# A change to a kernel

A Trainium2 kernel in raw Bass. Each change is traced through the code before it is run; then its result is given, and at the end why.

## The inputs

From the reference program:

~~~python
D_MODEL = 1024
BATCH = 1
SEQ = 256
DEPTH = 1
DEC_BATCH = 8
DEC_SEQ = 16
PAST_LEN = 128
CHUNK = 64
MIX_WIDTH = D_MODEL
HEAD_DIM = 64
ATTN_WIDTH = MIX_WIDTH // 2
ATTN_HEADS = ATTN_WIDTH // HEAD_DIM
CONV_DIM = MIX_WIDTH - ATTN_WIDTH
CONV_GROUPS = CONV_DIM // HEAD_DIM
CONV_K = 3
PROJ_COLS = 3 * ATTN_WIDTH + ATTN_HEADS + 3 * CONV_DIM
Q_BLOCK = 128
N_GROUPS = 4
EXPERTS_PER_GROUP = 8
TOP_K_IN_GROUP = 2
D_EXPERT = 256
RMS_EPS = 1e-6
FORGET_BIAS_INIT = 3.0
kernel_name = "hybrid_fox_shortconv_hiermoe_stream_step"
_drawn_inputs = setup_inputs
def setup_inputs(seed: int = 0) -> dict:
    key = jax.random.key(seed)
    ks = jax.random.split(key, 20)
    nrm = jax.random.normal
    f32 = jnp.float32
    return {
        "x_prompt": nrm(ks[0], (BATCH, SEQ, D_MODEL), f32),
        "x_sample": nrm(ks[1], (DEC_BATCH, DEC_SEQ, D_MODEL), f32),
        "cache_k": nrm(ks[2], (DEPTH, DEC_BATCH, PAST_LEN, ATTN_HEADS, HEAD_DIM), f32),
        "cache_v": nrm(ks[3], (DEPTH, DEC_BATCH, PAST_LEN, ATTN_HEADS, HEAD_DIM), f32),
        "cache_logf": jax.nn.log_sigmoid(FORGET_BIAS_INIT + nrm(ks[4], (DEPTH, DEC_BATCH, PAST_LEN, ATTN_HEADS), f32)),
        "state_conv": nrm(ks[5], (DEPTH, DEC_BATCH, CONV_K - 1, CONV_DIM), f32),
        "norm_mix_g": 1.0 + 0.02 * nrm(ks[6], (DEPTH, D_MODEL), f32),
        "w_in": nrm(ks[7], (DEPTH, D_MODEL, PROJ_COLS), f32) * D_MODEL ** -0.5,
        "b_forget": FORGET_BIAS_INIT + 0.5 * nrm(ks[8], (DEPTH, ATTN_HEADS), f32),
        "conv_w": nrm(ks[9], (DEPTH, CONV_K, CONV_DIM), f32) * CONV_K ** -0.5,
        "norm_attn_g": 1.0 + 0.02 * nrm(ks[10], (DEPTH, ATTN_WIDTH), f32),
        "norm_conv_g": 1.0 + 0.02 * nrm(ks[11], (DEPTH, CONV_DIM), f32),
        "w_out": nrm(ks[12], (DEPTH, MIX_WIDTH, D_MODEL), f32) * MIX_WIDTH ** -0.5,
        "norm_ffn_g": 1.0 + 0.02 * nrm(ks[13], (DEPTH, D_MODEL), f32),
        "w_router_group": nrm(ks[14], (DEPTH, D_MODEL, N_GROUPS), f32) * D_MODEL ** -0.5,
        "b_router_group": 0.01 * nrm(ks[15], (DEPTH, N_GROUPS), f32),
        "w_router_expert": nrm(ks[16], (DEPTH, N_GROUPS, D_MODEL, EXPERTS_PER_GROUP), f32) * D_MODEL ** -0.5,
        "b_router_expert": 0.01 * nrm(ks[17], (DEPTH, N_GROUPS, EXPERTS_PER_GROUP), f32),
        "w_expert_gate_up": nrm(ks[18], (DEPTH, N_GROUPS, EXPERTS_PER_GROUP, D_MODEL, 2 * D_EXPERT), f32) * D_MODEL ** -0.5,
        "w_expert_down": nrm(ks[19], (DEPTH, N_GROUPS, EXPERTS_PER_GROUP, D_EXPERT, D_MODEL), f32) * D_EXPERT ** -0.5,
        "norm_final_g": 1.0 + 0.02 * nrm(jax.random.fold_in(key, 99), (D_MODEL,), f32),
    }
def setup_inputs(seed=0):
    import zlib
    import numpy as np
    out = dict(_drawn_inputs(seed))
    spreads = {}
    factors = {'norm_attn_g': 11.781,
     'norm_conv_g': 11.954,
     'b_router_group': 64.0,
     'b_router_expert': 33.192,
     'norm_final_g': 8.105,
     'norm_ffn_g': 5.068}
    for name, (base, spread) in spreads.items():
        noise = np.random.default_rng([zlib.crc32(name.encode()), seed]).standard_normal(out[name].shape)
        drawn = base * np.exp(spread * noise) if base else spread * noise
        out[name] = __import__('jax').numpy.asarray(drawn.astype(out[name].dtype))
    for name, factor in factors.items():
        out[name] = (out[name] * factor).astype(out[name].dtype)
    return out
~~~

## The kernel

This version passes the check below. Parts that the changes do not touch are left out, as marked.

~~~python
import concourse.bass as bass
from concourse import mybir
from contextlib import ExitStack
P = 128
D = 1024
KT = D // P
SEQ = 256
NB = 8
NQ = 16
PAST = 128
H = 8
HD = 64
A = H * HD
C = D - A
CT = C // P
NTOK = SEQ + NB * NQ
TT = NTOK // P
QT = SEQ // P
G = 4
EG = 8
E = G * EG
F = 256
FT = F // P
EPS = 1e-6
NEG = -1.0e30
SLOTS = 32
WIDE = 4
LIST = NTOK
PAIRS = 2 * NTOK
QUADS = E // WIDE
HALF_K = KT // 2
FAR = 1.0e6
RING = 4
MAXOV = PAIRS // SLOTS
OVROWS = 16 * -(-(MAXOV + 1) // 16)
CONSTS = 20
UNITS = 2 * H + NB
def build(nc, a, o):
    f32 = mybir.dt.float32
    i32 = mybir.dt.int32
    u32 = mybir.dt.uint32
    ALU = mybir.AluOpType
    ACT = mybir.ActivationFunctionType
    AX = mybir.AxisListType.X
    w_in = a["w_in"].rearrange("(p k) n -> p k n", k=KT)
    w_gu = a["w_expert_gate_up"].rearrange("e (p k) n -> e p (k n)", k=KT)
    w_dn = a["w_expert_down"].rearrange("e (j p) n -> e p j n", p=P)
    cols = {"q": 0, "k": A, "v": 2 * A, "f": 3 * A, "B": 3 * A + H, "C": 3 * A + H + C, "h": 3 * A + H + 2 * C}
    ctx = ExitStack()
    with ctx:
        def sb(name, shape, dt=f32):
            return ctx.enter_context(nc.sbuf_tensor(name, shape, dt))
        def sem(name):
            return ctx.enter_context(nc.semaphore(name))
# ... lines 55 to 66 left out
        X = sb("X", [P, TT, D])
        r_xs = sb("r_xs", [P, 4096])
# ... lines 69 to 71 left out
        y_rows = r_xs[:, 0:D]
        key_rows = r_xs[:, D:D + 2 * NTOK].rearrange("p (c t) -> p c t", c=2)
        pickT0 = r_xs[:, D + 2 * NTOK:D + 3 * NTOK]
        pickT = r_xs[:, D + 3 * NTOK:D + 4 * NTOK]
# ... lines 76 to 83 left out
        xn2 = r_qz[:, 0:TT * D].rearrange("p (t d) -> p t d", t=TT)
# ... lines 85 to 87 left out
        V = sb("V", [P, TT, A])
        BT = sb("BT", [P, CT, NTOK])
        oB = sb("oB", [P, CT, NTOK])
# ... lines 91 to 95 left out
        oT = sb("oT", [P, CT, NTOK])
        r_kc = sb("r_kc", [P, 2, 512])
# ... lines 98 to 102 left out
        r_pr = sb("r_pr", [P, 512])
        probs = [r_pr[:, 256 * i:256 * (i + 1)] for i in range(2)]
        small = r_pr[0:5 * CT, 0:P]
        pnorm = [sb(f"pnorm{i}", [P, 256]) for i in range(2)]
        pT = [sb(f"pT{i}", [P, 256]) for i in range(2)]
        BT_flat = BT[:, :, :].rearrange("p c t -> p (c t)")
        pick = [BT_flat[:, NTOK * i:NTOK * (i + 1)].rearrange("p (t s) -> p t s", t=TT) for i in range(2)]
        pick0 = BT_flat[:, 2 * NTOK:3 * NTOK].rearrange("p (t s) -> p t s", t=TT)
        ranked = BT_flat[:, 3 * NTOK:3 * NTOK + 2 * TT * SLOTS].rearrange("p (c t s) -> p c t s", c=2, t=TT)
        slot_no = r_U[:, D:D + P]
        tmpc = sb("tmpc", [P, NTOK])
        gbc = r_U[:, 0:D]
        ident = sb("ident", [P, P])
        ones = sb("ones", [P, P])
        t_le = sb("t_le", [P, P])
        t_lt = sb("t_lt", [P, P])
        t_gt = sb("t_gt", [P, P])
        t_str = sb("t_str", [P, P])
        causal = sb("causal", [P, P])
        causal_s = sb("causal_s", [P, NQ])
        iota_q = sb("iota_q", [P, NQ])
# ... lines 124 to 200 left out
        okey = over_v([P, 2, TT])
        wt = over_v([P, 2, TT])
# ... lines 203 to 205 left out
        ovi = over_v([P, E])
        ovx = over_v([P, E])
        ovr = over_v([P, 4])
        ov_base = over_v([P, OVROWS])
        base_now = sb("base_now", [P, 1])
        ov_regs = over_v([1, 3 * OVROWS], i32)
        hT = over_v([P, FT, P])
        banks = [ctx.enter_context(nc.psum_tensor(f"bank{i}", [P, 512], f32)) for i in range(8)]
        bT, bG, bS, bO = banks[0:2], banks[2:4], banks[4:6], banks[6:8]
        bC = [bG[1], bS[1]]
# ... lines 216 to 267 left out
        ovr_done = sem("ovr_done")
        ovr_full = sem("ovr_full")
        ovr_regs = sem("ovr_regs")
# ... lines 271 to 284 left out
        c_full = sem("c_full")
# ... lines 286 to 294 left out
        glu_c = sem("glu_chain")
        glu_done = sem("glu_done")
        ht_full = sem("ht_full")
        ht_evac = sem("ht_evac")
        y_half = sem("y_half")
        y_full = sem("y_full")
        y_evac_a = sem("y_evac_a")
        y_evac_d = sem("y_evac_d")
        pe_paced = sem("pe_paced")
        ov_w = sem("ov_w")
        ov_base_set = sem("ov_base_set")
        ov_pick = sem("ov_pick")
        ov_no = sem("ov_no")
        ov_idx = sem("ov_idx")
        ov_xt = sem("ov_xt")
        ov_xe = sem("ov_xe")
        ov_gu = sem("ov_gu")
        ov_ex = sem("ov_ex")
        ov_c = sem("ov_chain")
# ... lines 314 to 323 left out
        T_X, T_SMALL, T_STATE, T_K = 0, KT, KT + 1, KT + 2
# ... lines 325 to 334 left out
        AFTER = [("lg", 1), ("ssA", 2), ("oA", 2, 0), ("oA", 2, 1), ("x2", 2), ("lg", 2)]
        jobs_at[UNITS + 3] = AFTER
        at = {key: n for n in jobs_at for key in jobs_at[n]}
# ... lines 338 to 370 left out
        T_LAST = t_jobs
# ... lines 372 to 385 left out
        def unit(n):
            return (n % H, n // H) if n < 2 * H else (None, n - 2 * H)
        block = ctx.enter_context(nc.Block())
        @block.sync
        def _(sp):
# ... lines 391 to 413 left out
            sp.dma_start(br[:, G:G + E], a["b_router_expert"].partition_broadcast(P)).then_inc(ld_rt, 16)
            for half, job in ((0, CT), (1, 2 * CT)):
                sp.wait_ge(g_full, job)
                sp.dma_start(wo[half], a["w_out"][half * A:(half + 1) * A, :].rearrange("(c p) n -> p c n", p=P)).then_inc(ld_wo[half], 16)
            def load_up(n, h, half):
                ks = slice(half * HALF_K * 2 * F, (half + 1) * HALF_K * 2 * F)
                sp.dma_start(gu_ring[:, h, ks], w_gu[n * WIDE + h][:, ks]).then_inc(ld_gu[half][h], 16)
            def load_down(n, h):
                sp.dma_start(dn_ring[:, h, :].rearrange("p (j n) -> p j n", j=FT), w_dn[n * WIDE + h]).then_inc(ld_dn[h], 16)
            sp.wait_ge(g_full, g_of["B", CT - 1] + 1)
            for half in range(2):
                for h in (2, 3):
                    load_up(0, h, half)
            for h in range(WIDE):
                load_down(0, h)
            sp.wait_ge(g_full, g_of["ssB",] + 1)
            sp.dma_start(gbc, a["norm_ffn_g"].partition_broadcast(P)).then_inc(ld_gain, 16)
            for b in range(4, NB):
                sp.wait_ge(t_full, t_kc[b - 4] + 1)
# ... lines 433 to 440 left out
                sp.wait_ge(gu_mid, n)
                for h in range(WIDE):
                    load_up(n, h, 0)
                sp.wait_ge(gu_full, n)
                for h in range(WIDE):
                    load_up(n, h, 1)
                sp.wait_ge(y_full, n)
                for h in range(WIDE):
                    load_down(n, h)
            sp.wait_ge(ovr_regs, 1)
            sp.wait_ge(y_full, QUADS)
            n_ov = sp.value_load(ov_regs[0:1, 2 * OVROWS:2 * OVROWS + 1], min_val=0, max_val=MAXOV)
            with sp.If(n_ov > 0):
                with sp.Fori(0, n_ov) as i:
                    sp.wait_ge(y_full, i + QUADS)
                    e = sp.value_load(ov_regs[0:1, bass.ds(i, 1)], min_val=0, max_val=E - 1)
                    sp.dma_start(gu_ring[:, 0, :], w_gu[e]).then_inc(ov_w, 16)
                    sp.dma_start(dn_ring[:, 0, :].rearrange("p (j n) -> p j n", j=FT), w_dn[e]).then_inc(ov_w, 16)
        @block.gpsimd
        def _(pool):
            g = nc.gpsimd
            g.memset(ident[:, :], 0.0).then_inc(consts, 1)
            g.memset(ones[:, :], 1.0).then_inc(consts, 1)
            pool.wait_ge(consts, 2)
            g.affine_select(out=ident[:, :], in_=ident[:, :], compare_op=ALU.not_equal, fill=1.0, base=0,
                            pattern=[[-1, P]], channel_multiplier=1).then_inc(consts, 1)
# ... lines 467 to 472 left out
            g.memset(causal[:, :], 0.0).then_inc(consts, 1)
            pool.wait_ge(consts, 7)
            g.affine_select(out=t_str[:, :].rearrange("p (b q) -> p b q", b=NB),
                            in_=t_le[:, :].rearrange("p (b q) -> p b q", b=NB), compare_op=ALU.is_ge, fill=0.0,
# ... lines 477 to 509 left out
            def gains(o_part, sq, gain, k):
                w = o_part.shape[2]
                g.tensor_tensor(sq, o_part, o_part, ALU.mult).then_inc(sq_done, 1)
                pool.wait_ge(sq_done, k)
                g.tensor_tensor(o_part, o_part, gain.unsqueeze(2).to_broadcast([P, CT, w]), ALU.mult).then_inc(gain_done, 1)
            def gains_a(t):
                pool.wait_ge(o_evac, UNITS if t == TT - 1 else (t + 1) * H)
                ts = slice(t * P, (t + 1) * P)
                gains(oT[:, :, ts], sqA[:, :, ts], gA, t + 2)
            def spread_lf(b):
                if b >= 2:
                    pool.wait_ge(s_full, 2 * H + b - 1)
                g.tensor_copy(lfx[b % 2][:, :, :], lfc[:, b, :].unsqueeze(2).to_broadcast([P, H, NQ])).then_inc(lfx_done, 1)
            pool.wait_ge(ld_small, 7 * 16)
            spread_lf(0)
            spread_lf(1)
            pool.wait_ge(t_evac, T_SMALL + 1)
            pool.wait_ge(conv_done, CT)
            gains(oB[:, :, :], sqB[:, :, :], gB, 1)
            gains_a(0)
            spread_lf(2)
            spread_lf(3)
            gains_a(1)
            for b in range(4, NB):
                spread_lf(b)
            pool.wait_ge(g_full, g_of["ssB",] + 1)
            g.iota(slot_no, [[1, P]], base=0, channel_multiplier=0, allow_small_or_imprecise_dtypes=True).then_inc(slot_no_done, 1)
            gains_a(2)
            pool.wait_ge(t_evac, T_LAST + 1)
            pool.dma_start(o["conv_p"], last_row[0:2, :]).then_inc(st_out, 16)
            pool.dma_start(o["conv_s"], last_row[2:2 + 2 * NB, :]).then_inc(st_out, 16)
            pool.wait_ge(st_krow[0], 32)
            pool.wait_ge(st_krow[1], 16)
            pool.wait_ge(st_out, 16 * 4)
        @block.scalar
        def _(act):
            s = nc.scalar
            chain = [0]
            def link(ins):
                chain[0] += 1
                ins.then_inc(act_chain, 1)
                act.wait_ge(act_chain, chain[0])
# ... lines 552 to 556 left out
            link(s.activation(nln[:, 0:TT], nv[:, 0:TT], ACT.Ln))
            s.activation(nr0[:, 0:TT], nln[:, 0:TT], ACT.Exp, scale=-0.5).then_inc(nr1_done, 1)
            act.wait_ge(ld_gmix, 16)
            for k in range(KT):
                act.wait_ge(t_full, T_X + k + 1)
                s.activation(xT[:, k, :], bT[(T_X + k) % 2][:, 0:NTOK], ACT.Copy, scale=gmix[:, k:k + 1]).then_inc(t_evac, 1)
            act.wait_ge(t_full, T_SMALL + 1)
            s.activation(smallT[:, :], bT[T_SMALL % 2][:, 0:5 * CT], ACT.Copy).then_inc(t_evac, 1)
# ... lines 565 to 596 left out
            def estimate(key):
                if key[0] == "nr2":
                    act.wait_ge(nv2_done, key[1] + 1)
                    cs = slice(6 + key[1], 7 + key[1])
                else:
                    act.wait_ge(*g_place[g_of[key]])
                    cs = slice(TT, 2 * TT) if key == ("ssB",) else slice(key[1], key[1] + 1)
                link(s.activation(nln[:, cs], nv[:, cs], ACT.Ln))
                s.activation(nr0[:, cs], nln[:, cs], ACT.Exp, scale=-0.5).then_inc(nr_done, 1)
            def square(t):
                act.wait_ge(*g_place[g_of["oA", t, 1]])
                s.activation(x2T[:, t, :, :].rearrange("p k q -> p (k q)"), X[:, t, :], ACT.Square, accum_out=ss[:, TT + t:TT + t + 1]).then_inc(ss2_done, 1)
            def x2_evac(t):
                act.wait_ge(ss2_done, t + 1)
                for half in range(2):
                    j = t_x2[t] + half
                    act.wait_ge(t_full, j + 1)
                    s.activation(x2T[:, t, 4 * half:4 * half + 4, :], bT[j % 2][:, :].rearrange("p (k q) -> p k q", k=4),
                                 ACT.Copy).then_inc(t_evac, 1)
            def scale_rows(t):
                act.wait_ge(rs2_done, t + 1)
                act.wait_ge(t_full, t_x2[t] + 2)
                s.activation(xn2[:, t, :], xn2[:, t, :], ACT.Copy, scale=rs2[:, t:t + 1]).then_inc(xn2_scaled, 1)
# ... lines 620 to 668 left out
            def rows_evac(n):
                for half in range(2):
                    act.wait_ge(xgt_full, n * 2 + (half + 1))
                    if half == 0 and n >= 2:
                        act.wait_ge(gu_full, n - 1)
                    s.activation(xgT[n % 2][:, 4 * half:4 * half + 4, :], bT[half][:, :].rearrange("p (k q) -> p k q", k=4),
                                 ACT.Copy).then_inc(xgt_evac, 1)
            def gate_exp(n):
                act.wait_ge(gu_full, n + 1)
                if n >= 2:
                    act.wait_ge(glu_done, n - 1)
                s.activation(glu[n % 2][:, 0:F], bG[0][:, 0:F], ACT.Exp, scale=-1.0).then_inc(gexp, 1)
            def step(n):
                if n + 1 < QUADS:
                    rows_evac(n + 1)
                act.wait_ge(ht_full, n + 1)
                if n >= 1:
                    act.wait_ge(y_full, n)
                s.activation(hT[:, :, :], bS[0][:, 0:FT * P].rearrange("p (j q) -> p j q", j=FT), ACT.Copy).then_inc(ht_evac, 1)
                act.wait_ge(y_half, n + 1)
                if n == 0:
                    act.wait_ge(w_done, 1)
                else:
                    act.wait_ge(c_full, 2 * TT * n)
                s.activation(y_rows[:, 0:512], bO[0][:, :], ACT.Copy, scale=w_all[:, n:n + 1]).then_inc(y_evac_a, 1)
                if n + 1 < QUADS:
                    gate_exp(n + 1)
            rows_evac(0)
            act.wait_ge(keys_full, 1)
            for c in range(2):
                ins = s.activation(key_rows[:, c, :], bO[c][:, 0:NTOK], ACT.Copy)
            ins.then_inc(keys_done, 1)
            gate_exp(0)
            for n in range(QUADS):
                step(n)
            act.wait_ge(ovr_regs, 1)
            n_ov = act.value_load(ov_regs[0:1, 2 * OVROWS:2 * OVROWS + 1], min_val=0, max_val=MAXOV)
            with act.If(n_ov > 0):
                with act.Fori(0, n_ov) as i:
# ... lines 708 to 712 left out
                    act.wait_ge(ov_gu, i + 1)
                    s.activation(glu[0][0:SLOTS, 0:F], bG[0][0:SLOTS, 0:F], ACT.Exp, scale=-1.0).then_inc(ov_ex, 1)
                    act.wait_ge(ov_ht, i + 1)
                    s.activation(hT[:, :, 0:SLOTS], bS[0][:, 0:FT * SLOTS].rearrange("p (j q) -> p j q", j=FT), ACT.Copy).then_inc(ov_he, 1)
                    act.wait_ge(y_full, i + (QUADS + 1))
                    act.wait_ge(c_full, i * (2 * TT) + 2 * TT * QUADS)
                    act.wait_ge(ov_idx, i + 1)
                    s.activation(y_rows[0:SLOTS, 0:512], bO[0][0:SLOTS, :], ACT.Copy, scale=w_ov[0:SLOTS, :]).then_inc(y_evac_a, 1)
# ... lines 721 to 731 left out
        def _(dve):
            v = nc.vector
            chain = [0]
            def link(ins):
                chain[0] += 1
                ins.then_inc(dve_chain, 1)
                dve.wait_ge(dve_chain, chain[0])
            def inv_sqrt(out, n0, n1, done, count, ready=None):
                dve.wait_ge(done, count)
                link(v.tensor_tensor(nt[:, n0:n1], nr0[:, n0:n1], nr0[:, n0:n1], ALU.mult))
                link(v.tensor_tensor(nt[:, n0:n1], nt[:, n0:n1], nv[:, n0:n1], ALU.mult))
                link(v.tensor_scalar(nt[:, n0:n1], nt[:, n0:n1], -0.5, 1.5, ALU.mult, ALU.add))
                ins = v.tensor_tensor(out, nt[:, n0:n1], nr0[:, n0:n1], ALU.mult)
                if ready is None:
                    link(ins)
                else:
                    ins.then_inc(ready, 1)
# ... lines 749 to 823 left out
            def conv_in(j):
                ct = g_kinds[j][1]
                bank = bG[j % 2]
                dve.wait_ge(*g_place[g_of["C", ct]])
                dve.wait_ge(g_full, j + 1)
                v.tensor_tensor(Up[:, ct, 2:2 + SEQ], bank[:, 0:SEQ], oB[:, ct, 0:SEQ], ALU.mult)
                v.tensor_tensor(Us[:, ct, :, 2:2 + NQ], bank[:, SEQ:NTOK].rearrange("p (b q) -> p b q", b=NB),
                                oB[:, ct, SEQ:NTOK].rearrange("p (b q) -> p b q", b=NB), ALU.mult).then_inc(g_evac_dve, 1)
                dve.wait_ge(*g_place[j])
                v.tensor_copy(last[:, ct, 0:2], Up[:, ct, SEQ:SEQ + 2])
                v.tensor_copy(last[:, ct, 2:2 + 2 * NB].rearrange("p (b i) -> p b i", b=NB), Us[:, ct, :, NQ:NQ + 2])\
                    .then_inc(last_done, 1)
            def conv(ct):
                dve.wait_ge(*g_place[g_of["B", ct]])
                tp = tmpc[:, 0:SEQ]
                ts = tmpc[:, SEQ:NTOK].rearrange("p (b q) -> p b q", b=NB)
                w = [cw[:, i, ct:ct + 1] for i in range(3)]
                v.tensor_scalar(tp, Up[:, ct, 0:SEQ], w[0], None, ALU.mult)
                link(v.tensor_scalar(ts, Us[:, ct, :, 0:NQ], w[0], None, ALU.mult))
                for i in (1, 2):
                    v.scalar_tensor_tensor(tp, Up[:, ct, i:i + SEQ], w[i], tp, ALU.mult, ALU.add)
                    link(v.scalar_tensor_tensor(ts, Us[:, ct, :, i:i + NQ], w[i], ts, ALU.mult, ALU.add))
                v.tensor_tensor(oB[:, ct, :], tmpc[:, :], BT[:, ct, :], ALU.mult).then_inc(conv_done, 1)
# ... lines 847 to 871 left out
            def rstd(key):
                cs = slice(TT, 2 * TT) if key == ("ssB",) else slice(key[1], key[1] + 1)
                inv_sqrt(rs_ab[:, cs], cs.start, cs.stop, nr_done, nr_count[key])
            def nv2(t):
                dve.wait_ge(ss2_done, t + 1)
                v.tensor_scalar(nv[:, 6 + t:7 + t], ss[:, TT + t:TT + t + 1], 1.0 / D, EPS, ALU.mult, ALU.add).then_inc(nv2_done, 1)
            def gained_rows(t):
                dve.wait_ge(*g_place[g_of["oA", t, 0]])
                dve.wait_ge(*g_place[g_of["oA", t, 1]])
                if t == 0:
                    dve.wait_ge(ld_gain, 16)
                v.scalar_tensor_tensor(xn2[:, t, :].rearrange("p (k q) -> p k q", k=KT),
                                       X[:, t, :].rearrange("p (q k) -> p k q", k=KT), 1.0,
                                       gbc.rearrange("p (q k) -> p k q", k=KT), ALU.mult, ALU.mult).then_inc(xn2_done, 1)
            def rstd2(t):
                inv_sqrt(rs2[:, t:t + 1], 6 + t, 7 + t, nr_done, nr_count["nr2", t], rs2_done)
# ... lines 888 to 961 left out
            def pick_step(n):
                if n:
                    dve.wait_ge(pick_done, n)
                    v.tensor_scalar_add(slot_key[:, :, :], slot_key[:, :, :], -float(P)).then_inc(key_c, 1)
                    dve.wait_ge(key_c, n)
                if n >= 2:
                    dve.wait_ge(xgt_full, n * 2 - 2)
                for t in range(TT):
                    ins = v.tensor_scalar(pick0[:, t, :], slot_no, slot_key[:, 0, t:t + 1], None, ALU.is_equal)
                ins.then_inc(pick_c, 1)
                dve.wait_ge(pick_c, n + 1)
                for t in range(TT):
                    ins = v.scalar_tensor_tensor(pick[n % 2][:, t, :], slot_no, slot_key[:, 1, t:t + 1], pick0[:, t, :], ALU.is_equal, ALU.add)
                ins.then_inc(pick_done, 1)
# ... lines 976 to 989 left out
            dve.wait_ge(w_full, 1)
            v.tensor_copy(w_all[:, :], bS[0][:, 0:QUADS]).then_inc(w_done, 1)
            def overflow_table():
                link(v.tensor_scalar(ovc[:, :], cnt[:, :], float(SLOTS), None, ALU.is_gt))
                for j in range(2, (LIST + SLOTS - 1) // SLOTS):
                    link(v.scalar_tensor_tensor(ovc[:, :], cnt[:, :], float(SLOTS * j), ovc[:, :], ALU.is_gt, ALU.add))
                link(v.tensor_tensor_scan(ovi[:, :], ovc[:, :], ovc[:, :], 0.0, ALU.add, ALU.max))
                link(v.tensor_scalar(ovt[:, :], ovi[:, :], tok_id[:, 0:1], None, ALU.is_le))
                link(v.reduce_sum(ovr[:, 0:1], ovt[:, :], AX))
                link(v.tensor_tensor(ovx[:, :], ovt[:, :], ovc[:, :], ALU.mult))
                link(v.reduce_sum(ovr[:, 3:4], ovx[:, :], AX))
                link(v.tensor_tensor(ovr[:, 3:4], tok_id[:, 0:1], ovr[:, 3:4], ALU.subtract))
                link(v.tensor_scalar(ovr[:, 3:4], ovr[:, 3:4], 1.0, float(SLOTS), ALU.add, ALU.mult))
                link(v.scalar_tensor_tensor(ovr[:, 1:2], ovr[:, 0:1], float(LIST), ovr[:, 3:4], ALU.mult, ALU.add))
                v.tensor_copy(ovr[:, 2:3], ovi[:, E - 1:E]).then_inc(ovr_done, 1)
            def overflow_regs():
                dve.wait_ge(ovr_full, 1)
                v.tensor_copy(ov_base[:, :], bS[0][:, 3 * OVROWS:4 * OVROWS])
                v.tensor_copy(ov_regs[:, :], bS[0][0:1, 0:3 * OVROWS]).then_inc(ovr_regs, 1)
            def swiglu(n):
                gl, bank = glu[n % 2], bG[0]
                dve.wait_ge(gexp, n + 1)
                v.tensor_scalar_add(gl[:, 0:F], gl[:, 0:F], 1.0).then_inc(glu_c, 1)
                dve.wait_ge(glu_c, n * 3 + 1)
                v.reciprocal(gl[:, 0:F], gl[:, 0:F]).then_inc(glu_c, 1)
                dve.wait_ge(glu_c, n * 3 + 2)
                v.tensor_tensor(gl[:, 0:F], gl[:, 0:F], bank[:, 0:F], ALU.mult).then_inc(glu_c, 1)
                dve.wait_ge(glu_c, n * 3 + 3)
                if n >= 2:
                    dve.wait_ge(ht_full, n - 1)
                v.tensor_tensor(gl[:, F:2 * F], gl[:, 0:F], bank[:, F:2 * F], ALU.mult).then_inc(glu_done, 1)
            def turned(n):
                if n == 0:
                    dve.wait_ge(keys_done, 1)
                else:
                    dve.wait_ge(c_full, 2 * TT * n)
                v.tensor_scalar(pickT0, key_rows[:, 0, :], slot_id[:, n:n + 1], None, ALU.is_equal).then_inc(turned_c, 1)
                dve.wait_ge(turned_c, n + 1)
                v.scalar_tensor_tensor(pickT, key_rows[:, 1, :], slot_id[:, n:n + 1], pickT0, ALU.is_equal, ALU.add).then_inc(turned_done, 1)
            def add_rows(n):
                if n:
                    dve.wait_ge(c_evac, 2 * TT * n)
                for i in range(2 * TT):
                    j, half, t = 2 * TT * n + i, i // TT, i % TT
                    cs = slice(512 * half, 512 * half + 512)
                    dve.wait_ge(c_full, j + 1)
                    v.tensor_tensor(X[:, t, cs], X[:, t, cs], bC[j % 2][:, :], ALU.add).then_inc(c_evac, 1)
            def step(n):
                if n + 2 < QUADS:
                    pick_step(n + 2)
                turned(n)
                dve.wait_ge(y_full, n + 1)
                if n >= 1:
                    dve.wait_ge(c_full, 2 * TT * n)
                v.tensor_scalar(y_rows[:, 512:D], bO[1][:, :], w_all[:, n:n + 1], None, ALU.mult).then_inc(y_evac_d, 1)
                if n == 0:
                    overflow_regs()
                add_rows(n)
                if n + 1 < QUADS:
                    swiglu(n + 1)
            swiglu(0)
            overflow_table()
            for n in range(QUADS):
                step(n)
            dve.wait_ge(c_evac, 2 * TT * QUADS)
            dve.wait_ge(xgt_full, 2 * QUADS)
            dve.wait_ge(ovr_regs, 1)
            n_ov = dve.value_load(ov_regs[0:1, 2 * OVROWS:2 * OVROWS + 1], min_val=0, max_val=MAXOV)
            with dve.If(n_ov > 0):
                with dve.Fori(0, n_ov) as i:
                    v.tensor_copy(base_now[:, :], ov_base[:, bass.ds(i, 1)]).then_inc(ov_base_set, 1)
                    dve.wait_ge(ov_base_set, i + 1)
                    for c in range(2):
                        for t in range(TT):
                            ins = v.tensor_scalar(ranked[:, c, t, :], slot_no[:, 0:SLOTS], base_now[:, 0:1],
                                                  okey[:, c, t:t + 1], ALU.add, ALU.is_equal)
                    ins.then_inc(ov_c, 1)
                    dve.wait_ge(ov_c, i * 4 + 1)
                    v.tensor_tensor(pick[0][:, :, 0:SLOTS], ranked[:, 0, :, :], ranked[:, 1, :, :], ALU.add).then_inc(ov_pick, 1)
                    dve.wait_ge(ov_no, i + 1)
                    v.tensor_copy(w_ov[0:SLOTS, :], bS[0][0:SLOTS, 0:1])
                    v.tensor_copy(pickT[0:SLOTS, :], bS[1][0:SLOTS, 0:NTOK]).then_inc(ov_idx, 1)
                    gl, bank = glu[0][0:SLOTS, :], bG[0][0:SLOTS, :]
                    dve.wait_ge(ov_ex, i + 1)
                    v.tensor_scalar_add(gl[:, 0:F], gl[:, 0:F], 1.0).then_inc(ov_c, 1)
                    dve.wait_ge(ov_c, i * 4 + 2)
                    v.reciprocal(gl[:, 0:F], gl[:, 0:F]).then_inc(ov_c, 1)
                    dve.wait_ge(ov_c, i * 4 + 3)
                    v.tensor_tensor(gl[:, 0:F], gl[:, 0:F], bank[:, 0:F], ALU.mult).then_inc(ov_c, 1)
                    dve.wait_ge(ov_c, i * 4 + 4)
                    v.tensor_tensor(gl[:, F:2 * F], gl[:, 0:F], bank[:, F:2 * F], ALU.mult).then_inc(ov_glu, 1)
                    dve.wait_ge(y_full, i + (QUADS + 1))
                    dve.wait_ge(ov_idx, i + 1)
                    v.tensor_scalar(y_rows[0:SLOTS, 512:D], bO[1][0:SLOTS, :], w_ov[0:SLOTS, :], None, ALU.mult).then_inc(y_evac_d, 1)
                    for m in range(2 * TT):
                        half, t = m // TT, m % TT
# ... lines 1086 to 1100 left out
        def _(pe):
            te = nc.tensor
            def mm(out, lhsT, rhs, start=True, stop=True, **kw):
                return te.matmul(out, lhsT, rhs, start=start, stop=stop, **kw)
            def t_bank(j):
                if j >= 2:
                    pe.wait_ge(t_evac, j - 1)
                return bT[j % 2]
# ... lines 1109 to 1193 left out
            def probs_transpose(n):
                hd, q = unit(n)
                blocks = 2 if hd is None else q + 1
                bank = t_bank(t_p[n])
                pe.wait_ge(pn_done, n + 1)
                for k in range(blocks):
                    ins = te.transpose(bank[:, k * P:(k + 1) * P], pnorm[n % 2][:, k * P:(k + 1) * P], ident[:, :])
                ins.then_inc(t_full, 1)
# ... lines 1202 to 1220 left out
            def sums_of_squares(key):
                j = g_of[key]
                pe.wait_ge(*g_place[j - 2])
                pe.wait_ge(sq_done, 1 if key == ("ssB",) else key[1] + 2)
                for i, t in enumerate(range(TT) if key == ("ssB",) else [key[1]]):
                    for ct in range(CT):
                        ins = mm(bG[j % 2][:, i:i + 1], (sqB if key == ("ssB",) else sqA)[:, ct, t * P:(t + 1) * P], ones[:, 0:1],
                                 ct == 0, ct == CT - 1)
                ins.then_inc(g_full, 1)
            def out_project(key):
                (part, t, half), j = key, g_of[key]
                src, w = (oB, wo[1]) if part == "oB" else (oT, wo[0])
                pe.wait_ge(*g_place[j - 2])
                pe.wait_ge(ld_wo[1 if part == "oB" else 0], 16)
                pe.wait_ge(gain_done, 1 if part == "oB" else t + 2)
                for ct in range(CT):
                    ins = mm(bG[j % 2][:, :], src[:, ct, t * P:(t + 1) * P], w[:, ct, half * 512:(half + 1) * 512], ct == 0, ct == CT - 1)
                ins.then_inc(g_full, 1)
            def x2_transpose(t):
                pe.wait_ge(xn2_done, t + 1)
                for half in range(2):
                    bank = t_bank(t_x2[t] + half)
                    for k in range(4):
                        kk = half * 4 + k
                        ins = te.transpose(bank[:, k * P:(k + 1) * P], xn2[:, t, kk * P:(kk + 1) * P], ident[:, :])
                    ins.then_inc(t_full, 1)
            def router(key):
                t, j = key[1], g_of[key]
                pe.wait_ge(*g_place[j - 2])
                pe.wait_ge(ld_rt, 7 * 16)
                pe.wait_ge(t_evac, t_x2[t] + 2)
                for k in range(KT):
                    ins = mm(bG[j % 2][:, 0:G + E], x2T[:, t, k, :], wr[:, k, :], k == 0, k == KT - 1)
                ins.then_inc(g_full, 1)
            def job(key):
                if key[0] in "ChB":
                    project(g_of[key])
                elif key[0] in ("ssB", "ssA"):
                    sums_of_squares(key)
                elif key[0] in ("oB", "oA"):
                    out_project(key)
                elif key[0] == "x2":
                    x2_transpose(key[1])
                else:
                    router(key)
# ... lines 1266 to 1297 left out
            def pick_rows(n):
                pe.wait_ge(pick_done, n + 1)
                for k in range(KT):
                    if k % HALF_K == 0 and n >= 1:
                        pe.wait_ge(xgt_evac, n * 2 + (k // HALF_K - 1))
                    for t in range(TT):
                        ins = mm(bT[k // 4][:, (k % 4) * P:(k % 4 + 1) * P], xn2[:, t, k * P:(k + 1) * P], pick[n % 2][:, t, :],
                                 t == 0, t == TT - 1)
                    if k % 4 == 3:
                        ins.then_inc(xgt_full, 1)
            def gate_up(n):
                if n >= 1:
                    pe.wait_ge(glu_done, n)
                for half in range(2):
                    pe.wait_ge(xgt_evac, n * 2 + (half + 1))
                    for h in range(WIDE):
                        pe.wait_ge(ld_gu[half][h], n * 16 + 16)
                    for k in range(half * HALF_K, (half + 1) * HALF_K):
                        for h in range(WIDE):
                            rows = slice(h * SLOTS, (h + 1) * SLOTS)
                            ins = mm(bG[0][rows, :], xgT[n % 2][:, k, rows], gu_ring[:, h, k * 2 * F:(k + 1) * 2 * F], k == 0, k == KT - 1)
                    ins.then_inc(gu_full if half else gu_mid, 1)
            def hidden_transpose(n):
                pe.wait_ge(glu_done, n + 1)
                if n == 1:
                    pe.wait_ge(ovr_regs, 1)
                if n >= 1:
                    pe.wait_ge(ht_evac, n)
                for j in range(FT):
                    ins = te.transpose(bS[0][:, j * P:(j + 1) * P], glu[n % 2][:, F + j * P:F + (j + 1) * P], ident[:, :])
                ins.then_inc(ht_full, 1)
            def down(n):
                if n == 0:
                    pe.wait_ge(keys_done, 1)
                pe.wait_ge(ht_evac, n + 1)
                for h in range(WIDE):
                    pe.wait_ge(ld_dn[h], n * 16 + 16)
                for half, evac, done in ((0, y_evac_a, y_half), (1, y_evac_d, y_full)):
                    if n >= 1:
                        pe.wait_ge(evac, n)
                    for j in range(FT):
                        for h in range(WIDE):
                            rows = slice(h * SLOTS, (h + 1) * SLOTS)
                            ins = mm(bO[half][rows, :], hT[:, j, rows],
                                     dn_ring[:, h, j * D + half * 512:j * D + half * 512 + 512], j == 0, j == FT - 1)
                    ins.then_inc(done, 1)
            def combine(n):
                pe.wait_ge(turned_done, n + 1)
                for i in range(2 * TT):
                    j, half, t = 2 * TT * n + i, i // TT, i % TT
                    if t == 0:
                        pe.wait_ge(*((y_evac_a, n + 1) if half == 0 else (y_evac_d, n + 1)))
                    if j >= 2:
                        pe.wait_ge(c_evac, j - 1)
                    mm(bC[j % 2][:, :], pickT[:, t * P:(t + 1) * P], y_rows[:, half * 512:(half + 1) * 512]).then_inc(c_full, 1)
            def step(n):
                if n + 1 < QUADS:
                    pick_rows(n + 1)
                hidden_transpose(n)
                down(n)
                if n == 0:
                    overflow_turn()
                combine(n)
                if n + 1 < QUADS:
                    gate_up(n + 1)
            def overflow_turn():
                pe.wait_ge(ovr_done, 1)
                pe.wait_ge(ht_evac, 1)
                for c in range(3):
                    mm(bS[0][0:1, c * OVROWS:(c + 1) * OVROWS], ovr[0:OVROWS, c:c + 1], ident[0:OVROWS, 0:OVROWS])
                mm(bS[0][:, 3 * OVROWS:4 * OVROWS], ovr[0:OVROWS, 1:2].to_broadcast([OVROWS, P]), ident[0:OVROWS, 0:OVROWS]).then_inc(ovr_full, 1)
            pe.wait_ge(xn2_scaled, TT)
            pick_rows(0)
# ... lines 1371 to 1428 left out
SHAPES = {
# ... lines 1430 to 1435 left out
OUTPUTS = {
# ... lines 1437 to 1441 left out
def kernel(**inputs):
# ... lines 1443 to 1447 left out
    rows = [np.asarray(inputs["x_prompt"]).reshape(SEQ, D), np.asarray(inputs["x_sample"]).reshape(NB * NQ, D)]
# ... lines 1449 to 1451 left out
    for name, x in laid.items():
        x = np.ascontiguousarray(x)
        arrays[f"in_{name}"] = x
        a[name] = nc.dram_tensor(f"in_{name}", x.shape, mybir.dt.from_np(x.dtype), kind="ExternalInput").ap()
    for name, (shape, _) in OUTPUTS.items():
        o[name] = nc.dram_tensor(f"out_{name}", shape, mybir.dt.float32, kind="ExternalOutput").ap()
# ... lines 1458 to 1461 left out
~~~

## The check

Each version is built for the chip and then run in the instruction-level simulator with its race detector on. The run must end, and the outputs must be finite and agree with the reference within bounds. A version can fail by a data race, a semaphore race, a deadlock, NaN or inf, wrong values, a read of memory that it has not written, or a refusal by the build. The simulator fills memory that was never written with NaN and refuses most reads of bytes that still belong to an earlier tile.

## Change 1, to the kernel above

~~~diff
--- before.py
+++ after.py
@@ -34,6 +34,7 @@
 MAXOV = PAIRS // SLOTS
 OVROWS = 16 * -(-(MAXOV + 1) // 16)
 CONSTS = 20
+AT_GATHER, AT_UP, AT_DOWN, AT_ADD = 1, 2, 3, 4
 UNITS = 2 * H + NB
 def build(nc, a, o):
     f32 = mybir.dt.float32
@@ -111,6 +112,20 @@
         ranked = BT_flat[:, 3 * NTOK:3 * NTOK + 2 * TT * SLOTS].rearrange("p (c t s) -> p c t s", c=2, t=TT)
         slot_no = r_U[:, D:D + P]
         tmpc = sb("tmpc", [P, NTOK])
+        oB_flat = oB[:, :, :].rearrange("p c t -> p (c t)")
+        oT_flat = oT[:, :, :].rearrange("p c t -> p (c t)")
+        spare_gu = [oB_flat[:, 512 * i:512 * (i + 1)] for i in range(3)]
+        spare_gu += [oT_flat[:, 512 * i:512 * (i + 1)] for i in range(3)]
+        spare_gu += [r_kc[:, i, :] for i in range(2)]
+        free_xs = D + 4 * NTOK
+        spare_dn = [r_xs[:, free_xs + 512 * i:free_xs + 512 * (i + 1)] for i in range(3)] + [r_pr[:, :]]
+        sp_pickT = tmpc
+        sp_xgT = pnorm[0][:, 0:KT * SLOTS].rearrange("p (k s) -> p k s", k=KT)
+        sp_y = oB_flat[:, 0:D]
+        sp_pick = pT[0][:, 0:TT * SLOTS].rearrange("p (t s) -> p t s", t=TT)
+        sp_w = pT[0][:, 2 * P - 1:2 * P]
+        sp_glu = pT[1][:, 0:P]
+        sp_hT = pT[1][:, P:P + FT * SLOTS].rearrange("p (j s) -> p j s", j=FT)
         gbc = r_U[:, 0:D]
         ident = sb("ident", [P, P])
         ones = sb("ones", [P, P])
@@ -301,6 +316,21 @@
         y_evac_a = sem("y_evac_a")
         y_evac_d = sem("y_evac_d")
         pe_paced = sem("pe_paced")
+        sp_ld = sem("sp_ld")
+        sp_c = sem("sp_chain")
+        sp_sel = sem("sp_sel")
+        sp_xg_full = sem("sp_xg_full")
+        sp_xg_evac = sem("sp_xg_evac")
+        sp_w_evac = sem("sp_w_evac")
+        sp_gu_full = sem("sp_gu_full")
+        sp_gexp = sem("sp_gexp")
+        sp_pickT_evac = sem("sp_pickT_evac")
+        sp_glu_done = sem("sp_glu_done")
+        sp_ht_full = sem("sp_ht_full")
+        sp_ht_evac = sem("sp_ht_evac")
+        sp_y_zero = sem("sp_y_zero")
+        sp_y_full = sem("sp_y_full")
+        sp_y_evac = sem("sp_y_evac")
         ov_w = sem("ov_w")
         ov_base_set = sem("ov_base_set")
         ov_pick = sem("ov_pick")
@@ -420,6 +450,15 @@
                 sp.dma_start(gu_ring[:, h, ks], w_gu[n * WIDE + h][:, ks]).then_inc(ld_gu[half][h], 16)
             def load_down(n, h):
                 sp.dma_start(dn_ring[:, h, :].rearrange("p (j n) -> p j n", j=FT), w_dn[n * WIDE + h]).then_inc(ld_dn[h], 16)
+            def load_spare():
+                sp.wait_ge(ovr_regs, 1)
+                e = sp.value_load(ov_regs[0:1, 0:1], min_val=0, max_val=E - 1)
+                sp.dma_start(oB_flat, w_gu[e][:, 0:3 * 512]).then_inc(sp_ld, 16)
+                sp.dma_start(oT_flat, w_gu[e][:, 3 * 512:6 * 512]).then_inc(sp_ld, 16)
+                sp.dma_start(r_kc[:, :, :].rearrange("p i n -> p (i n)"), w_gu[e][:, 6 * 512:8 * 512]).then_inc(sp_ld, 16)
+                sp.dma_start(r_xs[:, free_xs:free_xs + D], w_dn[e][:, 0, :]).then_inc(sp_ld, 16)
+                sp.dma_start(spare_dn[2], w_dn[e][:, 1, 0:512]).then_inc(sp_ld, 16)
+                sp.dma_start(spare_dn[3], w_dn[e][:, 1, 512:D]).then_inc(sp_ld, 16)
             sp.wait_ge(g_full, g_of["B", CT - 1] + 1)
             for half in range(2):
                 for h in (2, 3):
@@ -447,13 +486,14 @@
                 sp.wait_ge(y_full, n)
                 for h in range(WIDE):
                     load_down(n, h)
-            sp.wait_ge(ovr_regs, 1)
+                if n == 1:
+                    load_spare()
             sp.wait_ge(y_full, QUADS)
             n_ov = sp.value_load(ov_regs[0:1, 2 * OVROWS:2 * OVROWS + 1], min_val=0, max_val=MAXOV)
             with sp.If(n_ov > 0):
                 with sp.Fori(0, n_ov) as i:
                     sp.wait_ge(y_full, i + QUADS)
-                    e = sp.value_load(ov_regs[0:1, bass.ds(i, 1)], min_val=0, max_val=E - 1)
+                    e = sp.value_load(ov_regs[0:1, 1:OVROWS][:, bass.ds(i, 1)], min_val=0, max_val=E - 1)
                     sp.dma_start(gu_ring[:, 0, :], w_gu[e]).then_inc(ov_w, 16)
                     sp.dma_start(dn_ring[:, 0, :].rearrange("p (j n) -> p j n", j=FT), w_dn[e]).then_inc(ov_w, 16)
         @block.gpsimd
@@ -535,6 +575,8 @@
             pool.wait_ge(g_full, g_of["ssB",] + 1)
             g.iota(slot_no, [[1, P]], base=0, channel_multiplier=0, allow_small_or_imprecise_dtypes=True).then_inc(slot_no_done, 1)
             gains_a(2)
+            pool.wait_ge(sp_gu_full, 1)
+            g.memset(sp_y, 0.0).then_inc(sp_y_zero, 1)
             pool.wait_ge(t_evac, T_LAST + 1)
             pool.dma_start(o["conv_p"], last_row[0:2, :]).then_inc(st_out, 16)
             pool.dma_start(o["conv_s"], last_row[2:2 + 2 * NB, :]).then_inc(st_out, 16)
@@ -691,6 +733,19 @@
                 else:
                     act.wait_ge(c_full, 2 * TT * n)
                 s.activation(y_rows[:, 0:512], bO[0][:, :], ACT.Copy, scale=w_all[:, n:n + 1]).then_inc(y_evac_a, 1)
+                if n == AT_GATHER:
+                    act.wait_ge(sp_w_evac, 1)
+                    s.activation(sp_xgT, bS[0][:, 256:512].rearrange("p (k s) -> p k s", k=KT), ACT.Copy).then_inc(sp_xg_evac, 1)
+                if n == AT_UP:
+                    act.wait_ge(sp_gu_full, 1)
+                    s.activation(sp_glu[:, 0:64], bS[0][:, 0:64], ACT.Exp, scale=-1.0).then_inc(sp_gexp, 1)
+                    s.activation(sp_pickT[:, :], bS[0][:, P:P + NTOK], ACT.Copy).then_inc(sp_pickT_evac, 1)
+                if n == AT_DOWN:
+                    act.wait_ge(sp_ht_full, 1)
+                    for up in range(2):
+                        rows = slice(64 * up, 64 * up + 64)
+                        src = bS[0][rows, 0:P].rearrange("p (j g s) -> p j g s", j=FT, g=2)[:, :, up, :]
+                        s.activation(sp_hT[rows, :, :], src, ACT.Copy).then_inc(sp_ht_evac, 1)
                 if n + 1 < QUADS:
                     gate_exp(n + 1)
             rows_evac(0)
@@ -1001,7 +1056,8 @@
                 link(v.tensor_tensor(ovr[:, 3:4], tok_id[:, 0:1], ovr[:, 3:4], ALU.subtract))
                 link(v.tensor_scalar(ovr[:, 3:4], ovr[:, 3:4], 1.0, float(SLOTS), ALU.add, ALU.mult))
                 link(v.scalar_tensor_tensor(ovr[:, 1:2], ovr[:, 0:1], float(LIST), ovr[:, 3:4], ALU.mult, ALU.add))
-                v.tensor_copy(ovr[:, 2:3], ovi[:, E - 1:E]).then_inc(ovr_done, 1)
+                link(v.tensor_scalar(ovr[:, 2:3], ovi[:, E - 1:E], -1.0, 0.0, ALU.add, ALU.max))
+                v.tensor_scalar(ovr[:, 0:1], ovr[:, 0:1], float(E - 1), None, ALU.min).then_inc(ovr_done, 1)
             def overflow_regs():
                 dve.wait_ge(ovr_full, 1)
                 v.tensor_copy(ov_base[:, :], bS[0][:, 3 * OVROWS:4 * OVROWS])
@@ -1034,7 +1090,39 @@
                     cs = slice(512 * half, 512 * half + 512)
                     dve.wait_ge(c_full, j + 1)
                     v.tensor_tensor(X[:, t, cs], X[:, t, cs], bC[j % 2][:, :], ALU.add).then_inc(c_evac, 1)
+            def spare_select():
+                for c in range(2):
+                    for t in range(TT):
+                        ins = v.tensor_scalar(ranked[:, c, t, :], slot_no[:, 0:SLOTS], ov_base[:, 0:1],
+                                              okey[:, c, t:t + 1], ALU.add, ALU.is_equal)
+                ins.then_inc(sp_c, 1)
+                dve.wait_ge(sp_c, 1)
+                v.tensor_tensor(sp_pick, ranked[:, 0, :, :], ranked[:, 1, :, :], ALU.add).then_inc(sp_sel, 1)
+            def spare_weight():
+                dve.wait_ge(sp_xg_full, 1)
+                v.tensor_copy(sp_w, bS[0][:, 0:1]).then_inc(sp_w_evac, 1)
+            def spare_swiglu():
+                gl, bank = sp_glu, bS[0]
+                dve.wait_ge(sp_gexp, 1)
+                dve.wait_ge(sp_pickT_evac, 1)
+                v.tensor_scalar_add(gl[:, 0:64], gl[:, 0:64], 1.0).then_inc(sp_c, 1)
+                dve.wait_ge(sp_c, 2)
+                v.reciprocal(gl[:, 0:64], gl[:, 0:64]).then_inc(sp_c, 1)
+                dve.wait_ge(sp_c, 3)
+                v.tensor_tensor(gl[:, 0:64], gl[:, 0:64], bank[:, 0:64], ALU.mult).then_inc(sp_c, 1)
+                dve.wait_ge(sp_c, 4)
+                v.tensor_tensor(gl[:, 64:128], gl[:, 0:64], bank[:, 64:128], ALU.mult).then_inc(sp_glu_done, 1)
+            def spare_rows():
+                dve.wait_ge(sp_y_full, 1)
+                dve.wait_ge(sp_w_evac, 1)
+                dve.wait_ge(sp_y_zero, 1)
+                for g in range(WIDE):
+                    rows = slice(g * SLOTS, (g + 1) * SLOTS)
+                    ins = v.tensor_scalar(sp_y[rows, g * 256:(g + 1) * 256], bS[0][rows, 256:512], sp_w[rows, :], None, ALU.mult)
+                ins.then_inc(sp_y_evac, 1)
             def step(n):
+                if n == AT_GATHER:
+                    spare_select()
                 if n + 2 < QUADS:
                     pick_step(n + 2)
                 turned(n)
@@ -1044,7 +1132,13 @@
                 v.tensor_scalar(y_rows[:, 512:D], bO[1][:, :], w_all[:, n:n + 1], None, ALU.mult).then_inc(y_evac_d, 1)
                 if n == 0:
                     overflow_regs()
+                if n == AT_GATHER:
+                    spare_weight()
                 add_rows(n)
+                if n == AT_UP:
+                    spare_swiglu()
+                if n == AT_DOWN:
+                    spare_rows()
                 if n + 1 < QUADS:
                     swiglu(n + 1)
             swiglu(0)
@@ -1057,7 +1151,7 @@
             n_ov = dve.value_load(ov_regs[0:1, 2 * OVROWS:2 * OVROWS + 1], min_val=0, max_val=MAXOV)
             with dve.If(n_ov > 0):
                 with dve.Fori(0, n_ov) as i:
-                    v.tensor_copy(base_now[:, :], ov_base[:, bass.ds(i, 1)]).then_inc(ov_base_set, 1)
+                    v.tensor_copy(base_now[:, :], ov_base[:, 1:OVROWS][:, bass.ds(i, 1)]).then_inc(ov_base_set, 1)
                     dve.wait_ge(ov_base_set, i + 1)
                     for c in range(2):
                         for t in range(TT):
@@ -1323,6 +1417,14 @@
                     pe.wait_ge(ovr_regs, 1)
                 if n >= 1:
                     pe.wait_ge(ht_evac, n)
+                if n == AT_GATHER + 1:
+                    pe.wait_ge(sp_xg_evac, 1)
+                    pe.wait_ge(sp_w_evac, 1)
+                if n == AT_UP + 1:
+                    pe.wait_ge(sp_pickT_evac, 1)
+                    pe.wait_ge(sp_glu_done, 1)
+                if n == AT_DOWN + 1:
+                    pe.wait_ge(sp_y_evac, 1)
                 for j in range(FT):
                     ins = te.transpose(bS[0][:, j * P:(j + 1) * P], glu[n % 2][:, F + j * P:F + (j + 1) * P], ident[:, :])
                 ins.then_inc(ht_full, 1)
@@ -1349,7 +1451,47 @@
                         pe.wait_ge(*((y_evac_a, n + 1) if half == 0 else (y_evac_d, n + 1)))
                     if j >= 2:
                         pe.wait_ge(c_evac, j - 1)
-                    mm(bC[j % 2][:, :], pickT[:, t * P:(t + 1) * P], y_rows[:, half * 512:(half + 1) * 512]).then_inc(c_full, 1)
+                    ins = mm(bC[j % 2][:, :], pickT[:, t * P:(t + 1) * P], y_rows[:, half * 512:(half + 1) * 512], True, n != AT_ADD)
+                    if n == AT_ADD:
+                        if j == 2 * TT * AT_ADD:
+                            pe.wait_ge(sp_pickT_evac, 1)
+                            pe.wait_ge(sp_y_evac, 1)
+                        ins = mm(bC[j % 2][:, :], sp_pickT[:, t * P:(t + 1) * P], sp_y[:, half * 512:(half + 1) * 512], False, True)
+                    ins.then_inc(c_full, 1)
+            def spare_gather():
+                pe.wait_ge(sp_sel, 1)
+                for k in range(KT):
+                    for t in range(TT):
+                        mm(bS[0][:, 256 + k * SLOTS:256 + (k + 1) * SLOTS], xn2[:, t, k * P:(k + 1) * P], sp_pick[:, t, :],
+                           t == 0, t == TT - 1)
+                for j in range(2 * TT):
+                    for g in range(WIDE):
+                        ins = mm(bS[0][g * SLOTS:(g + 1) * SLOTS, 0:1], ranked[:, j // TT, j % TT, :], wt[:, j // TT, j % TT:j % TT + 1],
+                                 j == 0, j == 2 * TT - 1)
+                ins.then_inc(sp_xg_full, 1)
+            def spare_up():
+                pe.wait_ge(sp_xg_evac, 1)
+                pe.wait_ge(sp_ld, 6 * 16)
+                for k in range(KT):
+                    both = spare_gu[k].rearrange("p (u g f) -> p u g f", u=2, g=WIDE)
+                    for g in range(WIDE):
+                        mm(bS[0][g * SLOTS:(g + 1) * SLOTS, 0:P], sp_xgT[:, k, :], both[:, :, g, :], k == 0, k == KT - 1)
+                for t in range(TT):
+                    for g in range(WIDE):
+                        ins = mm(bS[0][g * SLOTS:(g + 1) * SLOTS, P + t * P:P + (t + 1) * P], sp_pick[:, t, :], ident[:, :])
+                ins.then_inc(sp_gu_full, 1)
+            def spare_turn():
+                pe.wait_ge(sp_glu_done, 1)
+                for up in range(2):
+                    ins = mm(bS[0][64 * up:64 * up + 64, 0:P], sp_glu[:, 64:128], ident[:, :])
+                ins.then_inc(sp_ht_full, 1)
+            def spare_down():
+                pe.wait_ge(sp_ht_evac, 2)
+                for j in range(FT):
+                    for g in range(WIDE):
+                        ins = mm(bS[0][g * SLOTS:(g + 1) * SLOTS, 256:512], sp_hT[:, j, :],
+                                 spare_dn[2 * j + g // 2][:, (g % 2) * 256:(g % 2 + 1) * 256], j == 0, j == FT - 1)
+                ins.then_inc(sp_y_full, 1)
             def step(n):
                 if n + 1 < QUADS:
                     pick_rows(n + 1)
@@ -1357,7 +1499,15 @@
                 down(n)
                 if n == 0:
                     overflow_turn()
+                if n == AT_GATHER:
+                    spare_gather()
+                if n == AT_UP:
+                    spare_up()
+                if n == AT_DOWN:
+                    spare_turn()
                 combine(n)
+                if n == AT_DOWN:
+                    spare_down()
                 if n + 1 < QUADS:
                     gate_up(n + 1)
             def overflow_turn():
~~~

### Trace

1. Hunks in order.
 - Constants `AT_GATHER..AT_ADD` = 1..4.
 - Views: `spare_gu` on oB, oT, r_kc; `spare_dn` on r_xs 2560:4096 and r_pr; `sp_*` on tmpc, pnorm[0], pT[0], pT[1], oB.
 - Fifteen semaphores.
 - SP: `load_spare`, six DMAs on `sp_ld`; its `ovr_regs` wait moves; the dynamic index shifts by one.
 - Pool: memset of `sp_y`.
 - ACT: evacuations of bS[0] at n = 1, 2, 3.
 - DVE: table count minus one, expert clamp, four `spare_*` functions, shifted `ov_base`.
 - PE: waits in `hidden_transpose`, four `spare_*` functions, a second matmul in `combine(4)`.

2. Sizes. NTOK = 384, CT = 4, so oB_flat has 1536 columns = 3·512, and oT the same; r_kc gives two more, eight k slices in all. free_xs = 1024 + 1536 = 2560, and 2560 + 1536 = 4096, the end of r_xs; pickT ends at 2560. In pT[0], `sp_pick` is 0:96 and `sp_w` is column 255. In pT[1], `sp_glu` is 0:128 and `sp_hT` 128:192. Nothing overlaps except `sp_y` on spare_gu[0:2].

3. Table. MAXOV = 24, OVROWS = 32. With total T, column 2 becomes max(T−1, 0). Row 0 goes to the spare pass and rows 1..T−1 to the loop, whose views start at 1; i ≤ 23 fits 31 entries. With T = 0, is e out of range? Column 0 sums to 32, and `float(E - 1), None, ALU.min` makes it 31. Column 1 was formed earlier with 32·384 + 32 = 12320, and `link` orders that read before the clamp. Keys of the form expert·384 + rank stay below 12288, so nothing matches; the computation of `okey` is left out. The spare contribution is then zero and finite.

4. SP ordering. Loop trip 1 waits `y_full` 1, then `ovr_regs` 1 inside `load_spare`. `overflow_regs` runs in DVE step 0 and needs only PE's `overflow_turn`, so no cycle forms. Are the old readers of oB and oT finished? PE issued out_project before down(0), and matmuls complete in program order. Pool's last writes reach PE through `gain_done`. DVE's conv reads precede `conv_done`, which Pool awaited. The earlier uses of r_kc, r_xs and `last_row` are partly left out and cannot be judged here. The later trips still issue their ring loads, and the removed final `ovr_regs` wait is covered by the one at n = 1.

5. DVE step 1 reads `ov_base[:, 0:1]` as a pointer scalar. A same-engine read-after-write needs a semaphore, as the Trainium skill's VectorE page warns. Is there one? `swiglu(1)` incremented and waited on `glu_c` after the copy; DVE is a strict FIFO, and the copy of `ov_regs` also carries `ovr_regs`, which PE awaits. The gap is closed. `ranked` is complete at `sp_c` 1 before the add reads it.

6. Step 1 on bS[0]. PE `down(1)` waits `ht_evac` 2, so ACT has left the bank. `hidden_transpose(1)` awaited `ovr_regs`, so DVE has too. `spare_gather` writes 256:512, then column 0 in four quadrants. Does a later start flag damage a sum? By the PSUM page of the Trainium skill it clears bits, not data, and each k group has finished. In the weight sum, j is outer and g inner, with each g in its own quadrant. DVE copies column 0; ACT waits `sp_w_evac` before reading 256:512, so the two engines never meet in the bank. `hidden_transpose(2)` waits on both.

7. Waits of trip 1. PE needs `sp_sel`, issued at the head of DVE step 1. DVE `pick_step(3)` needs xgt_full 4, reached by pick_rows(1). DVE needs `y_full` 2 and ACT needs `y_half` 2, both before `spare_gather`. ACT's wait on `sp_w_evac` comes after its `y_evac_a`, so combine(1) is not starved. No cycle.

8. Step 2. `spare_up` waits `sp_ld` 96 = 6·16, all increments required. The rhs `both[:, :, g, :]` is 2×64 = 128 columns against a 128-column output; the counts match. Row group g gets gate f = 64g..64g+63 in 0:64 and up in 64:128. k is outer, and each quadrant's chain is started at k = 0. The pickT matmuls then fill 128:512, after `sp_xg_evac`, with four identical copies. ACT reads twice; DVE waits both `sp_gexp` and `sp_pickT_evac`. The `sp_c` targets 2, 3, 4 follow the select's 1. `hidden_transpose(3)` waits on ACT and DVE. Each product takes only one PSUM input, which is legal.

9. Pool waits `sp_gu_full` 1, after PE's last read of spare_gu, then zeroes `sp_y`. `sp_gu_full` carries the DMA completion through PE, so the overwrite is ordered. The wait delays the conv stores; does anyone need them before step 2? Only Pool's own `st_out` wait is printed.

10. Step 3. `spare_turn` writes h transposed to partitions 0:64 and 64:128. ACT picks block 2j + up, giving f = 128j + 64·up + f', which is exactly `(j p)` of w_dn. `sp_ht_evac` 2 comes from two ACT instructions in order. `spare_down` writes 256:512 from slice 2j + g//2: g = 3, j = 1 reads spare_dn[3] 256:512, which is output columns 768:1024. DVE places it at g·256 = 768. `sp_y_zero` is awaited first. `hidden_transpose(4)` waits `sp_y_evac`. DVE reaches `spare_rows` after add_rows(3), and combine(3) precedes spare_down on PE, so trip 3 moves.

11. Step 4, j = 24..29. The first matmul has start true, stop false; the second start false, stop true, back to back in the same bank. Only the second increments `c_full`. The four copies of pickT meet block-diagonal `sp_y`, so each output column receives exactly one quadrant's term, weighted once. For other n the stop is true and the increment is as before. The last trip, 7, holds no spare work.

12. Tail loop. Its `y_full` and `c_full` counts are offset by QUADS, and the spare pass increments neither. `ov_c` is separate from `sp_c`. The n_ov readers all use column 64, already reduced by one. The loop's `ranked` rewrite follows `c_evac` 48, well after PE's gather reads.

13. Weighing. No fault follows from printed lines. The riskiest new access is bS[0] shared by PE, ACT and DVE; the waits in `hidden_transpose` and ACT's `sp_w_evac` wait are among those that close it. What remains is aliasing with left-out users of r_kc, r_xs, r_pr and `last_row`, plus acceptance of the 3-D moving operand. The forecast is that it passes.

Verdict before the run: it passes the check (chance of passing: 77 in 100).

### Result

The version passed the check.

## Why change 1 passed

A near version failed with a data race:

~~~text
PsumBankConflict: PSUM bank conflict (core 0): PE WRITE(bank3) and the earlier PE WRITE(bank3) both use PSUM bank 3, partitions 0-31, and nothing orders them: the earlier instruction is PE instruction #1218 and engine PE is only synchronized with PE instructions through #1208. PSUM collision: two Tensor Engine matmuls from different row tiles (stationary operands at SBUF partitions 0 and 32, tiling mode 32x128) write the same PSUM bank quadrant (partitions 0-127 and 0-127) without ordering. The PE array runs different row tiles of one tiling mode concurrently; on trn2 this is NRT error 1004 (PSUM_COLLISION) at 4 or more fp32 columns per matmul and silently wrong sums at 1-2 columns.
[cut]
~~~

From that version to this one:

~~~diff
--- before.py
+++ after.py
@@ -122,5 +122,5 @@
         sp_pickT = tmpc
         sp_xgT = pnorm[0][:, 0:KT * SLOTS].rearrange("p (k s) -> p k s", k=KT)
-        sp_y = pnorm[1]
+        sp_y = oB_flat[:, 0:D]
         sp_pick = pT[0][:, 0:TT * SLOTS].rearrange("p (t s) -> p t s", t=TT)
         sp_w = pT[0][:, 2 * P - 1:2 * P]
@@ -329,4 +329,5 @@
         sp_ht_full = sem("sp_ht_full")
         sp_ht_evac = sem("sp_ht_evac")
+        sp_y_zero = sem("sp_y_zero")
         sp_y_full = sem("sp_y_full")
         sp_y_evac = sem("sp_y_evac")
@@ -575,4 +576,6 @@
             g.iota(slot_no, [[1, P]], base=0, channel_multiplier=0, allow_small_or_imprecise_dtypes=True).then_inc(slot_no_done, 1)
             gains_a(2)
+            pool.wait_ge(sp_gu_full, 1)
+            g.memset(sp_y, 0.0).then_inc(sp_y_zero, 1)
             pool.wait_ge(t_evac, T_LAST + 1)
             pool.dma_start(o["conv_p"], last_row[0:2, :]).then_inc(st_out, 16)
@@ -1113,5 +1116,9 @@
                 dve.wait_ge(sp_y_full, 1)
                 dve.wait_ge(sp_w_evac, 1)
-                v.tensor_scalar(sp_y[:, :], bS[0][:, 256:512], sp_w, None, ALU.mult).then_inc(sp_y_evac, 1)
+                dve.wait_ge(sp_y_zero, 1)
+                for g in range(WIDE):
+                    rows = slice(g * SLOTS, (g + 1) * SLOTS)
+                    ins = v.tensor_scalar(sp_y[rows, g * 256:(g + 1) * 256], bS[0][rows, 256:512], sp_w[rows, :], None, ALU.mult)
+                ins.then_inc(sp_y_evac, 1)
             def step(n):
                 if n == AT_GATHER:
@@ -1450,8 +1457,5 @@
                             pe.wait_ge(sp_pickT_evac, 1)
                             pe.wait_ge(sp_y_evac, 1)
-                        for g in (2 * half, 2 * half + 1):
-                            rows = slice(g * SLOTS, (g + 1) * SLOTS)
-                            ins = mm(bC[j % 2][:, (g % 2) * 256:(g % 2 + 1) * 256], sp_pickT[rows, t * P:(t + 1) * P], sp_y[rows, :],
-                                     False, g % 2 == 1, skip_group_check=True)
+                        ins = mm(bC[j % 2][:, :], sp_pickT[:, t * P:(t + 1) * P], sp_y[:, half * 512:(half + 1) * 512], False, True)
                     ins.then_inc(c_full, 1)
             def spare_gather():
~~~

The spare expert's result exists as four 256-column pieces in four partition groups of 32, and it must be added into the same bank as the ordinary combine. The delicate place is `combine(4)`. Here the spare add is `mm(bC[j % 2][:, :], sp_pickT[:, t * P:(t + 1) * P], sp_y[:, half * 512:(half + 1) * 512], False, True)`, with all 128 partitions as contraction.

The near version sliced `sp_pickT[rows, ...]` and `sp_y[rows, :]`, so `g` = 0 and 1 used row tiles at partitions 0 and 32. Both wrote 128 partitions of the same bank. The message names exactly this: stationary operands at 0 and 32, tiling mode 32x128, bank3, which is `bG[1]`, so `bC[0]`. The pair is likely the two `g` matmuls of one even `j`. The rule is in the message and in the Trainium skill's PSUM page: different row tiles of one tiling mode may not write one bank quadrant unordered.

Full contraction needs zeros off the diagonal. Pool's `g.memset(sp_y, 0.0)` supplies them, after `sp_gu_full` ends PE's reads of the aliased weights. DVE waits `sp_y_zero` and then writes `sp_y[rows, g * 256:(g + 1) * 256]`. The four identical `sp_pickT` copies then contribute one quadrant each. The stop-false first matmul and start-false second accumulate in program order.

On a chip. No chip run of this version is shown, and a pass in the simulator leaves that open.

The trace in hindsight. The forecast was right. Step 11 decided it: the four copies of pickT meet block-diagonal `sp_y`, one quadrant per output column. Steps 9 and 10 supply the zeroing order. However, no step tests row tiles of the stationary operand, the near version's fault, and step 13 ranks bS[0] as the riskiest access instead of the spare add in `combine`. Steps 3 and 4 rested on left-out lines (`okey`, earlier uses of r_kc, r_xs and `last_row`). The pass settles, for the simulator, the aliasing doubt and the acceptance of the 3-D moving operand.

To carry over. When a matmul is added whose operands are partition slices shorter than 128, check whether different start partitions make row tiles that write one PSUM bank quadrant unordered. If full contraction with zero padding replaces them, check who zeroes the padding and after which last read.
